# A change to a kernel

A Trainium2 kernel in raw Bass. Each change is traced through the code before it is run; then its result is given, and at the end why.

## The inputs

From the reference program:

~~~python
D_MODEL = 1024
BATCH = 1
SEQ = 1024
DEPTH = 1
N_MIXERS = 2
EPS = 1e-6
GDN_QK_HEADS = 8
GDN_V_HEADS = 16
GDN_HEAD_DIM = 128
GDN_CONV = 4
GDN_CHUNK = 64
GDN_QK_W = GDN_QK_HEADS * GDN_HEAD_DIM
GDN_V_W = GDN_V_HEADS * GDN_HEAD_DIM
GDN_CONV_W = 2 * GDN_QK_W + GDN_V_W
GDN_IN = GDN_CONV_W + GDN_V_W + 2 * GDN_V_HEADS
NSA_HEADS = 16
NSA_GROUPS = 4
NSA_HPG = NSA_HEADS // NSA_GROUPS
NSA_HEAD_DIM = 64
NSA_CMP_LEN = 32
NSA_CMP_STRIDE = 16
NSA_SLC_LEN = 64
NSA_TOP_K = 8
NSA_WINDOW = 512
NSA_QBLOCK = 128
NSA_Q_W = NSA_HEADS * NSA_HEAD_DIM
NSA_KV_W = NSA_GROUPS * NSA_HEAD_DIM
NSA_IN = 2 * NSA_Q_W + 6 * NSA_KV_W + 3 * NSA_HEADS
REL_BUCKETS = 32
REL_MAX_DIST = 128
NEG_INF = -1e30
N_HEADS_A = 4
HEAD_DIM_A = 64
W_A = N_HEADS_A * 2 * HEAD_DIM_A
N_HEADS_B = 4
HEAD_DIM_B = D_MODEL // 8
W_B = N_HEADS_B * HEAD_DIM_B
CONV_W = 4
Q_BLOCK = 128
MLSTM_CHUNK = 64
N_IN = 4 * W_A + 5 * W_B + 2 * N_HEADS_B + 2 * D_MODEL
_drawn_inputs = setup_inputs
def setup_inputs(seed=0):
    out = dict(first_inputs(seed))
    for name, value in second_inputs(seed + 1).items():
        if name != "x":
            out[name + "_2"] = value
    return out
def setup_inputs(seed=0):
    import zlib
    import numpy as np
    out = dict(_drawn_inputs(seed))
    spreads = {}
    factors = {'ada_b': 3.06}
    for name, (base, spread) in spreads.items():
        noise = np.random.default_rng([zlib.crc32(name.encode()), seed]).standard_normal(out[name].shape)
        drawn = base * np.exp(spread * noise) if base else spread * noise
        out[name] = jnp.asarray(drawn.astype(out[name].dtype))
    for name, factor in factors.items():
        out[name] = (out[name] * factor).astype(out[name].dtype)
    return out
~~~

## The kernel

This version passes the check below. Parts that the changes do not touch are left out, as marked.

~~~python
from contextlib import ExitStack
import numpy as np
import concourse.bass as bass
from concourse import mybir
F32 = mybir.dt.float32
F32R = mybir.dt.float32r
ALU = mybir.AluOpType
ACT = mybir.ActivationFunctionType
AX = mybir.AxisListType.X
P = 128
D = 1024
T = 1024
KD = D // P
NT = T // P
HALF = 512
EPS = 1e-6
QK_HEADS = 8
V_HEADS = 16
# ... lines 19 to 33 left out
def stage_norm(nc, ctx, io, keep):
    own = ExitStack()
    with own:
        def sb(name, shape, dt=F32):
            return own.enter_context(nc.sbuf_tensor(name, shape, dt))
        def ps(name):
            return own.enter_context(nc.psum_tensor(name, [P, HALF], F32))
        sem = nc.alloc_semaphore
# ... lines 42 to 57 left out
        h_hi, h_lo = keep["h_hi"], keep["h_lo"]
# ... lines 59 to 62 left out
        const_in = keep["const_in"]
        eps_set = keep["eps_set"]
# ... lines 65 to 80 left out
        def sync(sp, first_weights, next_weights, constants):
            sp.dma_start(cond[:], io["c"].broadcast_to([P, D])).then_inc(cond_in, 16)
            for dst, src in ((keep["ones"], io["ones"]), (keep["ident"], io["ident"])):
                sp.dma_start(dst[:], src).then_inc(const_in, 16)
            for k in range(KD):
                sp.dma_start(x_sb[:, k, :], io["xT"][:, k, :]).then_inc(x_in[k], 16)
            for dst, src in ((ada_b, io["ada_b"]), (g_col, io["norm_g"])):
                sp.dma_start(dst[:], src).then_inc(small_in, 16)
# ... lines 89 to 101 left out
        def scalar(act):
# ... lines 103 to 112 left out
            for i in range(2):
                nc.scalar.activation(rinv[:, i * HALF:(i + 1) * HALF], ps_ss[i][:], ACT.Ln,
                                     scale=1.0 / D, bias=keep["eps"][:, 0:1]).then_inc(ln_done, 1)
# ... lines 116 to 126 left out
        def tensor(pe, pieces):
            pe.wait_ge(const_in, 32)
            for j in range(KD // 2):
                pe.wait_ge(pair_done, j + 1)
                for i in range(2):
                    last = nc.tensor.matmul(ps_ss[i][:], keep["ones"][:], sq[:, 2 * j % 4, i * HALF:(i + 1) * HALF],
# ... lines 133 to 141 left out
        def vector(dve, split):
# ... lines 143 to 158 left out
            nc.vector.memset(keep["eps"][:], EPS).then_inc(eps_set, 1)
# ... lines 160 to 180 left out
        def vector_gate(dve):
# ... lines 182 to 185 left out
            nc.vector.tensor_tensor(keep["gate"][:], sums[:, 2 * KD:3 * KD], ada_b[:, 2 * KD:3 * KD], ALU.add
# ... lines 187 to 189 left out
N_CONV = [4] * QK_HEADS + [0]
Z_SHARE = (0, 2, 2, 1, 2, 1, 2, 1, 5)
CARRIED = (3, 5, 7)
JOB_AT = [1 + sum(N_CONV[:i]) + sum(Z_SHARE[:i]) for i in range(QK_HEADS + 2)]
SLOTS = NT + 2
AHEAD = 10
def plan(i):
# ... lines 197 to 204 left out
    def finish(s):
# ... lines 206 to 215 left out
        if j == 1 and N_CONV[i]:
            for m, (square, total, scale) in enumerate(((1, 5, 6), (7, 11, 14), (17, 22, 23), (24, 28, 30))):
                w = (m // 2, m % 2)
                behind.append((square, ("nsquare",) + w))
# ... lines 220 to 258 left out
    ahead = i < QK_HEADS
# ... lines 260 to 295 left out
def stage_deltanet(nc, ctx, io, keep, norm):
    own = ExitStack()
    with own:
        def sb(name, shape, dt=F32):
            return own.enter_context(nc.sbuf_tensor(name, shape, dt))
        def ps(name):
            return own.enter_context(nc.psum_tensor(name, [P, HALF], F32))
        sem = nc.alloc_semaphore
        h_hi, h_lo, ident, ones = keep["h_hi"], keep["h_lo"], keep["ident"], keep["ones"]
        w_raw, w_hi, w_lo, tri, conv_w, adt = (keep[n] for n in ("w_raw", "w_hi", "w_lo", "tri", "conv_w", "adt"))
# ... lines 306 to 314 left out
        U = sb("U", [P, NT, 2, P])
        AL = sb("AL", [P, BLK, BLK])
        UL = sb("UL", [P, BLK, BLK])
        lane_tmp = sb("lane_tmp", [P, 256])
        TD = sb("TD", [P, 2 * NT, 2 * BLK])
        PM = sb("PM", [P, 2 * NT, 2 * BLK])
        nsq = PM[:].rearrange("p u t -> p (u t)")[:, 0:HALF]
        nrm = [PM[:].rearrange("p u t -> p (u t)")[:, HALF:2 * HALF], sb("nrm", [P, HALF])[:]]
        S = sb("S", [P, 2, P])
        Dl = sb("Dl", [P, 2, P])
        vn = sb("vn", [P, 2, P])
        oT = sb("oT", [P, 2, 2, P])
        cols = sb("cols", [P, NT, 64])
        eg = sb("eg", [P, NT, V_HEADS])
        nbe = sb("nbe", [P, NT, V_HEADS])
        edl = sb("edl", [P, NT, 2])
        gl = sb("gl", [P, NT, 2])
        qbias = sb("qbias", [P, 2])
        p_job = [ps("p_job0"), ps("p_job1")]
        p_mone, p_mtwo, p_turn, p_pre = ps("p_mone"), ps("p_mtwo"), ps("p_turn"), ps("p_pre")
        p_head = [ps("p_head0"), ps("p_head1")]
        p_query = [p_mone, p_mtwo]
        grow = vb[:].rearrange("p a b c -> p (a b c)")[:, 0:T]
        gt0 = vb[:].rearrange("p a b c -> p (a b c)")[:, T:2 * T]
        gt1 = kd[:].rearrange("p a b c -> p (a b c)")[:, 0:T]
        N_IT = QK_HEADS + 1
        N_JOBS = JOB_AT[-1]
        plans = [plan(i) for i in range(N_IT)]
        cst = sem("b_cst")
        w_in = sem("b_w_in"); w_hi_done = sem("b_w_hi"); w_lo_done = sem("b_w_lo")
        half_done = sem("b_half"); evac_done = sem("b_evac"); conv_step = sem("b_conv")
        pad_set = sem("b_pad"); silu_done = sem("b_silu")
        nsq_done = sem("b_nsq"); nss_done = sem("b_nss"); nln = sem("b_nln"); nexp = sem("b_nexp"); nmul = sem("b_nmul")
        z_stored = [sem("b_zst0"), sem("b_zst1")]
        g_act = sem("b_gact"); g_dve = sem("b_gdve"); g_pe = sem("b_gpe"); g_out = sem("b_gout")
        rows_in = sem("b_rows")
        diff_done = sem("b_diff"); mask_done = sem("b_mask"); decay_done = sem("b_decay"); dbeta_done = sem("b_dbeta")
        edge_dve = sem("b_edged"); edge_act = sem("b_edgea"); gl_done = sem("b_gl"); qexp = sem("b_qexp"); qd_done = sem("b_qd")
        gram_ready = sem("b_gram"); gram_used = sem("b_gramu")
        v_ready = sem("b_vr"); vb_done = sem("b_vb"); k_ready = sem("b_kr"); kd_done = sem("b_kd")
        relayed = sem("b_relay"); al_in = sem("b_alin"); eye_in = sem("b_eyein"); lane_done = sem("b_lane")
        turned = sem("b_turned"); ul_out = sem("b_ulout"); diag_in = sem("b_diag"); u_zero = sem("b_uzero")
# ... lines 357 to 363 stand in the diff
        Uu = U[:].rearrange("p c a t -> p (c a) t")
        atu = at[:].rearrange("p c a t -> p (c a) t")
        TL = AL
        def job(i, j):
            return JOB_AT[i] + j
        def conv_dst(i, j):
            return (qv[:, 0, :], kT[:, i % 2, :], qv[:, 1, :], qv[:, 2, :])[j]
        def slot(i, c):
            return (NT * i + c) % SLOTS
        def gams(i, b):
            return gam[:, slot(i, 2 * b):slot(i, 2 * b) + 2]
        def job_bank(J, h):
            return (p_mone, p_mtwo)[h] if J == 1 else p_job[h]
        def k_bank(p):
            return p_job[1] if p else p_mone
        def z_head(i, j):
            return job(i, j) - 1 - sum(N_CONV[:i + (j >= 0)])
        def first_right(J):
            return [i for i in range(2, N_IT) if J == JOB_AT[i] - (i in CARRIED)]
        def before(J):
            i = max(i for i in range(N_IT) if JOB_AT[i] <= J)
            return i, J - JOB_AT[i]
        def blk(n):
            return slice(n * BLK, (n + 1) * BLK)
        def grid(bank, lo, hi, w, n0, n1):
            return bank[lo:hi, 0:(n1 - n0) * w].rearrange("p (u t) -> p u t", t=w)
        with nc.Block() as block:
            @block.sync
            def _(sp):
                def load(J):
                    if J >= 1:
                        sp.wait_ge(w_lo_done, J)
                    sp.dma_start(w_raw[:], io["w1"][J]).then_inc(w_in, 16)
                def constants():
                    for dst, src in ((tri[:], io["tri"]), (conv_w[:], io["conv_w"]),
                                     (adt[32:48, 0:2], io["adt"])):
                        sp.dma_start(dst, src).then_inc(cst, 16)
                norm["sync"](sp, load, lambda: load(2), constants)
                for i in range(N_IT):
                    g = i - 1
                    for s in plans[i]:
                        if s[0] == "weights" and 2 < job(i, s[1]) + 2 < N_JOBS:
                            load(job(i, s[1]) + 2)
                        elif s[0] == "bcast":
                            if i == 0:
                                sp.wait_ge(g_dve, 11)
                                sp.wait_ge(g_act, 5)
                                sp.dma_start(io["grows"][0:V_HEADS, :], grow[0:V_HEADS, :]).then_inc(g_out, 16)
                                sp.dma_start(io["grows"][V_HEADS:2 * V_HEADS, :], grow[32:48, :]).then_inc(g_out, 16)
# ... lines 413 to 418 left out
                            for kind in range(2):
                                for a in range(2):
                                    r = kind * V_HEADS + 2 * i + a
# ... lines 422 to 425 left out
                            sp.wait_ge(gram_used, 2 * (4 * p + b) + 1)
                            if p >= 1:
                                sp.wait_ge(al_in, 16 * p)
                            for n in range(NB):
                                first = n * 2 * NT + 4 * b
                                sp.dma_start(io["a_lanes"][first:first + 4].rearrange("u s t -> s u t"),
                                             atu[blk(n), 4 * b:4 * b + 4, blk(n)]).then_inc(relayed, 16)
                        elif s[0] == "lanes_in":
                            if g >= 1:
                                sp.wait_ge(ul_out, 32 * g)
                            sp.dma_start(UL[0:LANES], io["eye"]).then_inc(eye_in, 16)
                            sp.wait_ge(relayed, 16 * 4 * NB * (g + 1))
                            sp.dma_start(AL[0:LANES], io["a_lanes"]).then_inc(al_in, 16)
                        elif s[0] == "lanes_out":
                            sp.wait_ge(lane_done, N_LANE * (g + 1))
                            if g >= 1:
                                sp.wait_ge(diag_in, N_DIAG * g)
                            sp.dma_start(io["u_lanes"], UL[0:LANES]).then_inc(ul_out, 16)
                            sp.wait_ge(turned, g + 1)
                            sp.dma_start(io["t_lanes"], TL[0:LANES]).then_inc(ul_out, 16)
                        elif s[0] == "diag_in":
                            if g >= 1:
                                sp.wait_ge(solve_ready, 2 * NT * g)
                            else:
                                sp.wait_ge(u_zero, 2)
                            sp.wait_ge(ul_out, 32 * (g + 1))
                            for n in range(NB - 1):
                                cut = blk(1) if n == 1 else blk(0)
                                sp.dma_start(TD[blk(n), :, cut], io["t_lanes"][n * 2 * NT:(n + 1) * 2 * NT].rearrange(
                                    "u t s -> t u s")).then_inc(diag_in, 16)
                            for n in range(NB):
                                sp.dma_start(Uu[blk(n), :, blk(n)], io["u_lanes"][n * 2 * NT:(n + 1) * 2 * NT].rearrange(
                                    "u s t -> s u t")).then_inc(diag_in, 16)
                        elif s[0] == "zstore":
                            J = job(i, s[1])
                            sp.wait_ge(evac_done, 2 * J + 2)
                            sp.dma_start(io["z_scr"][z_head(i, s[1])], pre[:, J % 2, TAPS - 1:]
                                         ).then_inc(z_stored[z_head(i, s[1]) % 2], 16)
                        elif s[0] == "write":
                            g, c = i - 1, s[1]
                            sp.wait_ge(o_done, NT * g + c + 1)
                            sp.dma_start(io["o_scr"][2 * g:2 * g + 2, :, c * P:(c + 1) * P].rearrange("a p t -> p a t"),
# ... lines 468 to 474 stand in the diff
                nc.gpsimd.memset(U[:], 0.0).then_inc(u_zero, 1)
                nc.gpsimd.memset(TD[:], 0.0).then_inc(u_zero, 1)
                pool.wait_ge(cst, 48)
                for i in range(N_IT):
                    g = i - 1
                    for s in plans[i]:
                        if s[0] == "decay":
                            b = s[2]
                            pool.wait_ge(diff_done, 4 * i + b + 1)
                            x = gams(i, b).rearrange("p a b c -> p (a b) c")
                            nc.gpsimd.tensor_tensor(x, x, bc(tri[:], 1, 4), ALU.add).then_inc(mask_done, 1)
                        elif s[0] == "dexp":
                            b = s[2]
                            pool.wait_ge(decay_done, 4 * i + b + 1)
                            if i >= 1:
                                pool.wait_ge(merge_ready, 4 * g + 3)
                            else:
                                pool.wait_ge(rows_in, 64)
                            for a in range(2):
                                last = nc.gpsimd.tensor_tensor(
                                    at[:, 2 * b:2 * b + 2, a, :], gams(i, b)[:, :, a, :],
                                    rows[:, 0, a, 2 * b * P:(2 * b + 2) * P].rearrange("p (c t) -> p c t", c=2),
                                    ALU.mult)
                                if a == 1:
                                    last.then_inc(dbeta_done, 1)
                        elif s[0] == "queries":
                            pool.wait_ge(qexp, s[1] + 1)
                            pool.wait_ge(nmul, 4 * (s[1] + 1))
                            nc.gpsimd.tensor_tensor(qd[:], qd[:], bc(qv[:, 0, :], 1, 2), ALU.mult).then_inc(qd_done, 1)
            @block.scalar
            def _(act):
                def evac(J, h, func=ACT.Copy):
                    act.wait_ge(half_done, 2 * J + h + 1)
                    nc.scalar.activation(pre[:, J % 2, TAPS - 1 + h * HALF:TAPS - 1 + (h + 1) * HALF], job_bank(J, h)[:],
                                         func).then_inc(evac_done, 1)
                norm["scalar"](act)
                def first_tap(i, j):
                    nc.scalar.activation(conv_dst(i, j), pre[:, job(i, j) % 2, 0:T], ACT.Copy,
                                         scale=conv_w[:, i, j, 0:1]).then_inc(conv_step, 1)
                act.wait_ge(cst, 48)
                nc.scalar.preload_act_table_set(EXP_LN)
                nc.scalar.activation(adt[32:48, 0:1], adt[32:48, 0:1], ACT.Exp).then_inc(g_act, 1)
# ... lines 517 to 532 left out
                for i in range(N_IT):
                    g = i - 1
                    for s in plans[i]:
# ... lines 536 to 572 left out
                        elif s[0] == "nsquare":
                            w, h = s[1:]
                            m = 4 * i + 2 * w + h
                            src = (qv[:, 0, :] if w == 0 else kT[:, i % 2, :])[:, h * HALF:(h + 1) * HALF]
# ... lines 577 to 583 left out
                            nc.scalar.activation(nsq, src, ACT.Square).then_inc(nsq_done, 1)
                        elif s[0] == "norm":
# ... lines 586 to 592 left out
                            nc.scalar.activation(nrm[m % 2], p_pre[:], ACT.Ln, bias=keep["eps"][:, 0:1]).then_inc(nln, 1)
# ... lines 594 to 617 left out
                        elif s[0] == "merge":
                            q = s[1]
                            act.wait_ge(merge_ready, 4 * g + q + 1)
                            if q == 0:
                                act.wait_ge(nmul, 4 * min(i + 1, QK_HEADS))
# ... lines 623 to 642 left out
                        elif s[0] == "write":
# ... lines 644 to 646 left out
                            if m >= 2:
                                act.wait_ge(o_stored[c % 2], 16 * (m // 2))
# ... lines 649 to 799 left out
            def _(dve):
# ... lines 801 to 818 left out
                def tap(i, j, q):
                    dst = conv_dst(i, j)
                    dve.wait_ge(conv_step, 16 * i + 4 * j + q)
                    nc.vector.scalar_tensor_tensor(dst, pre[:, job(i, j) % 2, q:q + T], conv_w[:, i, j, q:q + 1], dst,
                                                   ALU.mult, ALU.add).then_inc(conv_step, 1)
                dve.wait_ge(cst, 48)
# ... lines 825 to 841 left out
                for i in range(N_IT):
                    g = i - 1
                    for s in plans[i]:
# ... lines 845 to 853 left out
                        elif s[0] == "norm":
                            w, h = s[1:]
                            m = 4 * i + 2 * w + h
                            src = (qv[:, 0, :] if w == 0 else kT[:, i % 2, :])[:, h * HALF:(h + 1) * HALF]
                            dve.wait_ge(nexp, m + 1)
                            nc.vector.tensor_tensor(src, src, nrm[m % 2], ALU.mult).then_inc(nmul, 1)
# ... lines 860 to 937 left out
                        elif s[0] == "merge":
                            q = s[1]
                            dve.wait_ge(merge_ready, 4 * g + q + 1)
                            if q == 0:
                                dve.wait_ge(nmul, 4 * min(i + 1, QK_HEADS))
# ... lines 943 to 983 left out
def stage_out(nc, io, keep, own):
    if True:
        def sb(name, shape, dt=F32):
            return own.enter_context(nc.sbuf_tensor(name, shape, dt))
        sem = nc.alloc_semaphore
        h_hi, h_lo, ones, eps, ident = (keep[n] for n in ("h_hi", "h_lo", "ones", "eps", "ident"))
        y2_hi = sb("y2_hi", [P, V_HEADS - KD - 2, T], F32R)
        y2_lo = sb("y2_lo", [P, V_HEADS - KD - 2, T], F32R)
        next_hi, next_lo = keep["m_hi"], keep["m_lo"]
        x1 = sb("x1", [P, KD, T])
        W3 = 3 * P
        w_raw = keep["m_raw"][:].rearrange("p (q c) -> p q c", q=2)
        w_hi = sb("wo_hi", [P, 2, W3], F32R)
        w_lo = sb("wo_lo", [P, 2, W3], F32R)
        ob = sb("ob", [P, 3, T])
        zb = sb("zb", [P, 3, T])
        sq = sb("sq3", [P, 2, T])
        sq_hi, sq_lo = (part[:, V_HEADS - KD - 4:V_HEADS - KD - 2, :] for part in (y2_hi, y2_lo))
        ones_r = sb("ones_r", [P, P], F32R)
        rinv = sb("rinv3", [P, T])
        nw = sb("nw", [P, 1])
        fg = sb("fg", [P, KD])
        np_col = sb("np_col", [P, KD])
        fn = sb("fn", [P, KD])
        both = sb("both", [P, KD])
        p_out = [own.enter_context(nc.psum_tensor(f"p_out{i}", [P, HALF], F32)) for i in range(6)]
        p_ss = [own.enter_context(nc.psum_tensor(f"p_ss{i}", [P, HALF], F32)) for i in range(2)]
        p_s2 = p_out[4:6]
        rin2 = ob[:, 0, :]
        eps2 = sb("eps2", [P, 1])
        total = ob[:, 1:3, :]
        hn = [zb[:, q, :] for q in range(3)]
        def y(part, n):
            low, middle, high = ((h_hi, next_hi, y2_hi), (h_lo, next_lo, y2_lo))[part]
            if n < KD:
                return low[:, n, :]
            return middle[:, n - KD, :] if n < KD + 2 else high[:, n - KD - 2, :]
        cst = sem("c_cst"); x_in = sem("c_x"); o_in = [sem(f"c_o{q}") for q in range(3)]; z_in = [sem(f"c_z{q}") for q in range(3)]
        sq_done = sem("c_sq"); sqhi_done = sem("c_sqhi"); sqlo_done = sem("c_sqlo"); ones_set = sem("c_ones"); ss_done = sem("c_ss"); ln_done = sem("c_ln"); rinv_done = sem("c_rinv")
        gz_done = sem("c_gz"); y_done = sem("c_y"); yhi_done = sem("c_yhi"); ylo_done = sem("c_ylo")
        w_in = [sem("c_w0"), sem("c_w1")]; whi_done = sem("c_whi"); wlo_done = sem("c_wlo"); w_used = sem("c_wu")
        bank_used = sem("c_bank")
        sq2 = sem("c_sq2"); ss2 = sem("c_ss2"); ln2 = sem("c_ln2"); ri2 = sem("c_ri2")
        hh = sem("c_hh"); hhi = sem("c_hhi"); hlo = sem("c_hlo"); fn_set = sem("c_fn"); both_set = sem("c_both"); added = sem("c_add"); rt_ready = sem("c_rt"); rc_done = sem("c_rc"); x1_out = sem("c_x1o")
# ... lines 1028 to 1035 stand in the diff
                sp.dma_start(ob[:, m % 3, :], io["o_scr"][m]).then_inc(o_in[m % 3], 16)
            def load_w(m):
                q, n = steps[m]
                c0, cn = first_ch[q] * P, CH_PASS[q] * P
                if m >= 2:
                    sp.wait_ge(wlo_done, m - 1)
# ... lines 1042 to 1053 stand in the diff
                load_w(m)
            sp.wait_ge(wlo_done, len(steps))
            next_load(0)
            for k in range(KD):
                if k == first_ch[2]:
                    next_load(1)
                sp.wait_ge(bank_used, 2 * (k + 1))
                sp.dma_start(io["x1_scr"][k], x1[:, k, :]).then_inc(x1_out, 16)
            next_load(2)
            sp.wait_ge(x1_out, 16 * KD)
            sp.wait_ge(hlo, KD)
            sp.wait_ge(rc_done, 2)
        def scalar(act):
            def squares(k):
                act.wait_ge(both_set, 5)
                act.wait_ge(bank_used, 2 * (k + 1))
                for r in range(2):
                    if 2 <= k < KD - 1:
                        act.wait_ge(added, 2 * (k - 2) + r + 1)
                    elif k < 2:
                        act.wait_ge(ylo_done, V_HEADS)
                        act.wait_ge(ss_done, V_HEADS)
                    dst = total[:, r, :] if k == 0 else zb[:, r, :] if k == KD - 1 else sq[:, r, :]
                    nc.scalar.activation(dst, x1[:, k, :], ACT.Square,
                                         scale=(1.0 if r else both[:, k:k + 1])).then_inc(sq2, 1)
            nc.scalar.preload_act_table_set(EXP_LN)
            def square(n):
                act.wait_ge(o_in[n % 3], 16 * (n // 3 + 1))
                if n >= 2:
                    act.wait_ge(ss_done, n - 1)
# ... lines 1084 to 1095 stand in the diff
                    act.wait_ge(y_done, n)
                for i in range(2):
                    nc.scalar.activation(rinv[:, i * HALF:(i + 1) * HALF], p_ss[i][:], ACT.Ln,
                                         scale=1.0 / DH, bias=eps[:, 0:1]).then_inc(ln_done, 1)
                act.wait_ge(ln_done, 2 * n + 2)
                nc.scalar.activation(rinv[:], rinv[:], ACT.Exp, scale=-0.5).then_inc(rinv_done, 1)
                if n + 2 < V_HEADS:
                    square(n + 2)
                act.wait_ge(y_done, n + 1)
                nc.scalar.activation(y(0, n), zb[:, n % 3, :], ACT.Copy).then_inc(yhi_done, 1)
            for k in range(KD):
                squares(k)
            act.wait_ge(ss2, 1)
            for i in range(2):
                nc.scalar.activation(rin2[:, i * HALF:(i + 1) * HALF], p_s2[i][:], ACT.Ln, scale=1.0 / D,
                                     bias=eps2[:, 0:1]).then_inc(ln2, 1)
            act.wait_ge(ln2, 2)
            nc.scalar.activation(rin2, rin2, ACT.Exp, scale=-0.5).then_inc(ri2, 1)
            for k in range(KD):
                act.wait_ge(hh, k + 1)
                nc.scalar.activation(h_hi[:, k, :], hn[k % 3], ACT.Copy).then_inc(hhi, 1)
                if k == 1:
                    act.wait_ge(y_done, V_HEADS)
                    act.wait_ge(ss2, 2)
                    for i in range(2):
                        nc.scalar.activation(rinv[:, i * HALF:(i + 1) * HALF], p_ss[i][:], ACT.Ln, scale=1.0 / D,
                                             bias=eps[:, 0:1]).then_inc(ln2, 1)
                if k == 2:
                    act.wait_ge(ln2, 4)
                    nc.scalar.activation(rinv[:], rinv[:], ACT.Exp, scale=-0.5).then_inc(ri2, 1)
            act.wait_ge(rt_ready, 1)
            for i in range(2):
                nc.scalar.activation(keep["rin_col"][:, 4 * i:4 * i + 4], p_ss[i][:, 0::P], ACT.Copy
                                     ).then_inc(rc_done, 1)
            act.wait_ge(x1_out, 16 * KD)
            act.wait_ge(rc_done, 2)
        def tensor(pe, next_pieces):
            def sums(n):
                pe.wait_ge(sqlo_done, n + 1)
                if n >= 1:
                    pe.wait_ge(ln_done, 2 * n)
                for i in range(2):
                    cut = slice(i * HALF, (i + 1) * HALF)
# ... lines 1139 to 1144 left out
            def final_sums(r, part):
                bank = (p_s2, p_ss)[r]
                src = (total, sq, zb)[part]
                if part == 0:
                    pe.wait_ge(added, 2 * (KD - 3) - 1 + r)
                    pe.wait_ge(ln_done, 2 * V_HEADS)
# ... lines 1151 to 1153 left out
                for i in range(2):
                    last = nc.tensor.matmul(bank[i][:], ones[:], src[:, r, i * HALF:(i + 1) * HALF],
# ... lines 1156 to 1158 left out
            for m, (q, n) in enumerate(steps):
                if q == 2 and n == V_HEADS - 1:
# ... lines 1161 to 1164 left out
                for c in range(CH_PASS[q]):
                    if q == 0 and c == 2 and n + 2 < V_HEADS:
                        sums(n + 2)
                    hi, lo = w_hi[:, m % 2, c * P:(c + 1) * P], w_lo[:, m % 2, c * P:(c + 1) * P]
                    for i in range(2):
# ... lines 1170 to 1175 left out
                        last = nc.tensor.matmul(bank[:], lo, y(0, n)[:, cut], start=False,
                                                stop=(n == V_HEADS - 1))
# ... lines 1178 to 1191 left out
                next_pieces(k)
        def vector(dve, next_split):
            def drain(q):
                dve.wait_ge(w_used, V_HEADS * (q + 1))
                dve.wait_ge(x_in, 16)
                for c in range(CH_PASS[q]):
                    ch = first_ch[q] + c
                    for i in range(2):
                        cut = slice(i * HALF, (i + 1) * HALF)
                        nc.vector.scalar_tensor_tensor(x1[:, ch, cut], p_out[2 * c + i][:],
                                                       keep["gate"][:, ch:ch + 1], x1[:, ch, cut],
                                                       ALU.mult, ALU.add).then_inc(bank_used, 1)
            def low(k):
                dve.wait_ge(hhi, k + 1)
                nc.vector.tensor_tensor(h_lo[:, k, :], hn[k % 3], h_hi[:, k, :].bitcast(F32),
                                        ALU.subtract).then_inc(hlo, 1)
            def add_squares(k):
                for r in range(2):
                    dve.wait_ge(sq2, 2 * k + r + 1)
                    if k >= 2:
                        dve.wait_ge(added, 2 * (k - 2) + r + 1)
                    nc.vector.tensor_tensor(total[:, r, :], total[:, r, :], sq[:, r, :], ALU.add
                                            ).then_inc(added, 1)
            def split(m):
                q = steps[m][0]
                cn = CH_PASS[q] * P
                dve.wait_ge(w_in[m % 2], 16 * (m // 2 + 1))
                if m >= 2:
                    dve.wait_ge(w_used, m - 1)
                nc.vector.tensor_copy(w_hi[:, m % 2, 0:cn], w_raw[:, m % 2, 0:cn]).then_inc(whi_done, 1)
                dve.wait_ge(whi_done, m + 1)
                nc.vector.tensor_tensor(w_lo[:, m % 2, 0:cn], w_raw[:, m % 2, 0:cn],
                                        w_hi[:, m % 2, 0:cn].bitcast(F32), ALU.subtract).then_inc(wlo_done, 1)
            def gated(n):
                z = zb[:, n % 3, :]
                dve.wait_ge(o_in[n % 3], 16 * (n // 3 + 1))
                dve.wait_ge(z_in[n % 3], 16 * (n // 3 + 1))
                nc.vector.scalar_tensor_tensor(z, ob[:, n % 3, :], nw[:, 0:1], z,
                                               ALU.mult, ALU.mult).then_inc(gz_done, 1)
            def low_square(n):
                dve.wait_ge(sqhi_done, n + 1)
                if n >= 2:
                    dve.wait_ge(ss_done, n - 1)
                nc.vector.tensor_tensor(sq_lo[:, n % 2, :], sq[:, n % 2, :], sq_hi[:, n % 2, :].bitcast(F32),
                                        ALU.subtract).then_inc(sqlo_done, 1)
            nc.vector.tensor_copy(ones_r[:], ones[:]).then_inc(ones_set, 1)
            dve.wait_ge(cst, 48)
            nc.vector.tensor_tensor(fn[:], fg[:], np_col[:], ALU.mult).then_inc(fn_set, 1)
            nc.vector.memset(eps2[:], EPS * EPS).then_inc(both_set, 1)
            nc.vector.tensor_tensor(both[:], fg[:], fg[:], ALU.mult).then_inc(both_set, 1)
            dve.wait_ge(both_set, 2)
            nc.vector.tensor_scalar_add(both[:], both[:], EPS).then_inc(both_set, 1)
            dve.wait_ge(fn_set, 1)
            low_square(0)
            gated(0)
            low_square(1)
            for m, (q, n) in enumerate(steps):
                if q == 0:
                    z = zb[:, n % 3, :]
                    dve.wait_ge(gz_done, n + 1)
                    dve.wait_ge(rinv_done, n + 1)
                    nc.vector.tensor_tensor(z, z, rinv[:], ALU.mult).then_inc(y_done, 1)
                split(m)
                if q == 0:
                    if n + 2 < V_HEADS:
                        low_square(n + 2)
                    dve.wait_ge(yhi_done, n + 1)
                    nc.vector.tensor_tensor(y(1, n), z, y(0, n).bitcast(F32), ALU.subtract).then_inc(ylo_done, 1)
                    if n + 1 < V_HEADS:
                        gated(n + 1)
                elif n == 0:
                    drain(q - 1)
                elif q == 2 and n % 2 and 1 <= n // 2 < first_ch[2]:
                    add_squares(n // 2)
            dve.wait_ge(w_used, 2 * V_HEADS + KD + 2)
            next_split(0)
            drain(len(CH_PASS) - 1)
            next_split(1)
            dve.wait_ge(ri2, 1)
            dve.wait_ge(bank_used, 2 * KD)
            dve.wait_ge(sq2, 2 * KD)
            dve.wait_ge(ss2, 2)
            for k in range(KD):
                if k >= 3:
                    dve.wait_ge(hlo, k - 2)
                nc.vector.scalar_tensor_tensor(hn[k % 3], x1[:, k, :], fn[:, k:k + 1], rin2,
                                               ALU.mult, ALU.mult).then_inc(hh, 1)
                if k:
                    low(k - 1)
            low(KD - 1)
            dve.wait_ge(x1_out, 16 * KD)
            dve.wait_ge(rc_done, 2)
# ... lines 1284 to 1359 left out
def stage_mix(nc, io, keep, own):
    if True:
        def sb(name, shape, dt=F32):
            return own.enter_context(nc.sbuf_tensor(name, shape, dt))
        def ps(name, n=HALF):
            return own.enter_context(nc.psum_tensor(name, [P, n], F32))
        sem = nc.alloc_semaphore
        h_hi, h_lo, ident, ones = keep["h_hi"], keep["h_lo"], keep["ident"], keep["ones"]
        DV = DH + 1
        w_raw, w_hi, w_lo = keep["m_raw"], keep["m_hi"], keep["m_lo"]
# ... lines 1370 to 1421 left out
        cst = sem("d_cst"); lq_in = sem("d_lq")
# ... lines 1423 to 1466 left out
        def sync(sp, next_load):
            for dst, src in ((tri[:], io["tri"]), (conv_w[:], io["conv_w2"]), (bif[0:4, :], io["bif"])):
                sp.dma_start(dst, src).then_inc(cst, 16)
# ... lines 1470 to 1519 left out
        def scalar(act):
# ... lines 1521 to 1533 left out
            for i in range(N_IT):
                g = i - 1
                o, n = order[i]
                for s in plans[i]:
# ... lines 1538 to 1571 left out
                    elif s[0] == "silu":
                        dst = (qb, kb)[s[1]][:, i % 2, :]
                        act.wait_ge(conv_step, 8 * i + 4 * (s[1] + 1))
                        nc.scalar.activation(dst, dst, ACT.Silu).then_inc(silu_done, 1)
# ... lines 1576 to 1609 left out
                    elif s[0] == "cols":
# ... lines 1611 to 1614 left out
                        src = bank[:].rearrange("p (t c) -> p t c", c=P)
                        cut = slice(4 * h, 4 * h + 4)
                        if w == 0:
                            if g >= 1:
                                act.wait_ge(app_ready, NT * g)
                            nc.scalar.activation(va[:, cut, :], src, ACT.Copy).then_inc(cols_done, 1)
                        elif w == 1:
# ... lines 1622 to 1624 left out
                            nc.scalar.activation(v1[:, cut, 0:P], src, ACT.Copy).then_inc(cols_done, 1)
# ... lines 1626 to 1657 left out
        def tensor(pe):
            for i in range(N_IT):
                g = i - 1
                o, n = order[i]
                for s in plans[i]:
# ... lines 1663 to 1673 left out
                    elif s[0] == "cols":
# ... lines 1675 to 1684 left out
                        src = (vaT[:], vbT[:], kb[:, g % 2, :])[w]
                        for t in range(4):
                            last = nc.tensor.transpose(p_t[o[s] % 2][:, t * P:(t + 1) * P],
                                                       src[:, (4 * h + t) * P:(4 * h + t + 1) * P], ident[:])
# ... lines 1689 to 1751 left out
        def vector(dve):
# ... lines 1753 to 1761 left out
            dve.wait_ge(cst, 48)
# ... lines 1763 to 1795 left out
            for i in range(N_IT):
                g = i - 1
                o, n = order[i]
                for s in plans[i]:
                    if s[0] == "weights" and 3 < s[1] + 1:
                        split(dve, s[1] + 1)
                    elif s[0] == "tap":
                        j, q = s[1:]
                        base = 8 * i + 4 * j
                        dst = (qb, kb)[j][:, i % 2, :]
                        if q == 0:
# ... lines 1807 to 1809 left out
                            nc.vector.tensor_scalar(dst, pre[:, 0:T], conv_w[:, i, j, 0:1], None,
                                                    ALU.mult).then_inc(conv_step, 1)
                        else:
                            dve.wait_ge(conv_step, base + q)
                            nc.vector.scalar_tensor_tensor(dst, pre[:, q:q + T], conv_w[:, i, j, q:q + 1], dst,
# ... lines 1815 to 1911 left out
def stage_merge(nc, io, keep, own, mix):
    if True:
        def sb(name, shape, dt=F32):
            return own.enter_context(nc.sbuf_tensor(name, shape, dt))
        def ps(name):
            return own.enter_context(nc.psum_tensor(name, [P, HALF], F32))
        sem = nc.alloc_semaphore
        h_hi, h_lo, ident, ones, eps = (keep[n] for n in ("h_hi", "h_lo", "ident", "ones", "eps"))
# ... lines 1920 to 1923 left out
        w_raw = [keep["m_raw"][:], e_raw[:]]
        w_hi, w_lo = keep["m_hi"], keep["m_lo"]
# ... lines 1926 to 1935 left out
        cst = sem("e_cst"); nys = sem("e_nys"); in_a = [sem("e_ina0"), sem("e_ina1")]; in_g = sem("e_ing")
# ... lines 1937 to 1959 left out
        def sync(sp):
            sp.dma_start(ny[:], io["norm_y"]).then_inc(cst, 16)
# ... lines 1962 to 2001 left out
        def scalar(act):
            def square(n):
                if n < HA:
                    act.wait_ge(in_a[n % 2], 16 * (n // 2 + 1))
                else:
                    act.wait_ge(ob_done, n - HA + 1)
                if n >= 1:
                    act.wait_ge(ss_done, n)
                nc.scalar.activation(sq[:], ab[:, n % 2, :], ACT.Square).then_inc(sq_done, 1)
            def gate(J, dst):
                G = J if J < KD else KD + MERGE_JOBS[J][1]
                act.wait_ge(job_done, J + 1)
                for i in range(2):
                    nc.scalar.activation(dst[:, i * HALF:(i + 1) * HALF], banks[2 * (G % 2) + i][:],
# ... lines 2016 to 2022 left out
            square(0)
            for n in range(NY):
# ... lines 2025 to 2033 left out
                if n + 1 < NY:
                    square(n + 1)
# ... lines 2036 to 2149 left out
        def vector(dve):
# ... lines 2151 to 2174 left out
            dve.wait_ge(cst, 16)
# ... lines 2176 to 2227 left out
            for t in range(NT):
# ... lines 2229 to 2231 left out
                for i in range(2):
                    c = slice(i * HALF, (i + 1) * HALF)
                    last = nc.vector.scalar_tensor_tensor(fin[t % 2][:, c], banks[4 + 2 * (t % 2) + i][:],
                                                          keep["rin_col"][:, t:t + 1], fgr[:, c],
# ... lines 2236 to 2250 left out
def stage_after(nc, ctx, io, keep):
    first, second, third = ExitStack(), ExitStack(), ExitStack()
    with ExitStack() as front:
        for name, shape, dt in (("m_raw", [P, KD * P], F32), ("m_hi", [P, 2, KD * P], F32R),
                                ("m_lo", [P, 2, KD * P], F32R)):
            keep[name] = front.enter_context(nc.sbuf_tensor(name, shape, dt))
        with first:
            out = stage_out(nc, io, keep, first)
        with second:
            mix = stage_mix(nc, io, keep, second)
        with third:
            merge = stage_merge(nc, io, keep, third, mix)
# ... lines 2263 to 2319 left out
def _layout(inputs):
    a = {k: np.asarray(v) for k, v in inputs.items()}
    qk, vw = QK_HEADS * DH, V_HEADS * DH
    first = [[(0, 2 * qk + 2 * vw, 16), (32, 2 * qk + 2 * vw + 16, 16)]]
    conv = []
    for g in range(QK_HEADS + 1):
        if g < QK_HEADS:
# ... lines 2327 to 2336 left out
    second += [[(0, at2[name] + head * P, P)] for name, head in MIX_LIST[1:]]
    win2, cqk = a["w_in_2"][0], a["conv_qk_2"][0]
    gate0 = gates2 + 2 * HB
    ga = _tiles(win2, [[(0, gate0 + c * P, P)] for c in range(KD)])
    gb = _tiles(win2, [[(0, gate0 + D + c * P, P)] for c in range(KD)])
    wab = np.concatenate([_tiles(a["w_a_2"][0], [[(0, c * P, P)] for c in range(KD)]),
                          _tiles(a["w_b_2"][0], [[(0, c * P, P)] for c in range(KD)])], axis=2)
    m = {
        "xT": a["x"][0].transpose().reshape(KD, P, T).transpose(1, 0, 2),
        "c": a["c"].reshape(1, D),
        "ada_w": a["ada_w"][0][:, 0:2 * D].reshape(D, 2, KD, P).transpose(2, 3, 1, 0),
        "ada_g": a["ada_w"][0][:, 2 * D:].reshape(D, KD, P).transpose(1, 2, 0),
        "ada_b": _col(a["ada_b"][0]),
        "norm_g": _col(a["norm_g"][0]),
        "w1": _tiles(a["gdn_w_in"][0], first),
        "conv_w": np.stack([np.stack([cw[:, c:c + P].transpose() for c in own], axis=1) for own in conv], axis=1),
        "norm_w": _col(a["gdn_norm_w"][0]),
        "w_out": a["gdn_w_out"][0],
        "final_g": _col(a["final_g"]),
        "final_row": a["final_g"].reshape(1, D),
        "norm_pre": _col(a["norm_pre_2"][0]),
        "w2": _tiles(win2, second),
        "conv_w2": np.stack([np.stack([cqk[:, i * P:(i + 1) * P].transpose(),
                                       cqk[:, wb + i * P:wb + (i + 1) * P].transpose()], axis=1)
                             for i in range(HB)], axis=1),
        "bif": np.stack([a["b_if_2"][0, HB:], a["b_if_2"][0, :HB]], axis=1),
        "lq": a["lambda_qk_2"].reshape(1, 4 * DA),
        "w3": np.stack([{"ga": ga, "gb": gb, "ab": wab}[what][c] for what, c in MERGE_JOBS]),
        "norm_y": np.concatenate([_col(a["norm_a_2"][0]), _col(a["norm_b_2"][0])], axis=1),
        "w_out2": a["w_out_2"][0],
        "norm_post": a["norm_post_2"],
        "adt": np.stack([a["gdn_a_log"][0], a["gdn_dt_bias"][0]], axis=1),
    }
    m.update(_constants())
    return {k: np.ascontiguousarray(v) for k, v in m.items()}
def build(nc, io):
    with ExitStack() as ctx:
        def sb(name, shape, dt=F32):
            return ctx.enter_context(nc.sbuf_tensor(name, shape, dt))
        keep = {
            "ident": sb("ident", [P, P]), "ones": sb("ones", [P, P]), "eps": sb("eps", [P, 1]),
            "gate": sb("gate", [P, KD]), "rin_col": sb("rin_col", [P, NT]),
# ... lines 2379 to 2384 stand in the diff
                                    ("w_lo", [P, 2, KD * P], F32R), ("tri", [P, P], F32),
                                    ("conv_w", [P, QK_HEADS, 4, TAPS], F32), ("adt", [P, 3], F32)):
                keep[name] = front.enter_context(nc.sbuf_tensor(name, shape, dt))
            stage_deltanet(nc, ctx, io, keep, stage_norm(nc, ctx, io, keep))
        stage_after(nc, ctx, io, keep)
SCRATCH = {
    "grows": (2 * V_HEADS, T),
    "a_lanes": (LANES, BLK, BLK),
    "u_lanes": (LANES, BLK, BLK),
    "t_lanes": (LANES, BLK, BLK),
    "z_scr": (V_HEADS, P, T),
    "o_scr": (V_HEADS, P, T),
    "x1_scr": (KD, P, T),
    "mrows": (2 * HB, T),
    "g_scr": (3 * HB, P, T),
    "a_scr": (HA + HB, P, T),
}
def kernel(**inputs):
    import concourse.bacc as bacc
    from concourse.bass_utils import run_bass_kernel_spmd
    arrays = _layout(inputs)
    nc = bacc.Bacc("TRN2", target_bir_lowering=False, num_devices=1)
    io = {}
    for name, a in arrays.items():
        io[name] = nc.dram_tensor("in_" + name, a.shape, F32, kind="ExternalInput").ap()
    for name, shape in SCRATCH.items():
        io[name] = nc.dram_tensor(name, shape, F32, kind="Internal").ap()
    io["out"] = nc.dram_tensor("out_x", (T, D), F32, kind="ExternalOutput").ap()
    build(nc, io)
    r = run_bass_kernel_spmd(nc, [{"in_" + name: a for name, a in arrays.items()}], core_ids=[0])
    return r.results[0]["out_x"].reshape(1, T, D)
~~~

## The check

Each version is built for the chip and then run in the instruction-level simulator with its race detector on. The run must end, and the outputs must be finite and agree with the reference within bounds. A version can fail by a data race, a semaphore race, a deadlock, NaN or inf, wrong values, a read of memory that it has not written, or a refusal by the build. The simulator fills memory that was never written with NaN and refuses most reads of bytes that still belong to an earlier tile.

## Change 1, to the kernel above

~~~diff
--- before.py
+++ after.py
@@ -357,7 +357,7 @@
         merge_ready = sem("b_mready"); merge_act = sem("b_mact"); merge_dve = sem("b_mdve")
         read_ready = sem("b_read"); d_done = sem("b_d"); solve_ready = sem("b_solve"); vn_done = sem("b_vn")
         write_ready = sem("b_write"); state_ready = sem("b_state"); s_done = sem("b_s"); o_done = sem("b_o")
-        o_stored = [sem("b_os0"), sem("b_os1")]
+        o_stored = [sem("b_os0"), keep["o_stored"]]
         N_LANE = 2 * (BLK - 1)
         N_DIAG = 16 * (2 * NB - 1)
         N_ACT, N_DVE = 5, 4
@@ -468,7 +468,7 @@
                                          oT[:, c % 2]).then_inc(o_stored[c % 2], 16)
                 for q in range(2):
                     sp.wait_ge(z_stored[q], 16 * V_HEADS // 2)
-                    sp.wait_ge(o_stored[q], 16 * QK_HEADS * NT // 2)
+                sp.wait_ge(o_stored[0], 16 * QK_HEADS * NT // 2)
             @block.gpsimd
             def _(pool):
                 pool.wait_ge(norm["gate_set"], 1)
@@ -1028,8 +1028,6 @@
         steps = [(q, n) for q in range(len(CH_PASS)) for n in range(V_HEADS)]
         first_ch = [sum(CH_PASS[:q]) for q in range(len(CH_PASS))]
         def sync(sp, next_load):
-            for dst, src in ((nw, io["norm_w"]), (fg, io["final_g"]), (np_col, io["norm_pre"])):
-                sp.dma_start(dst[:], src).then_inc(cst, 16)
             def load_o(m):
                 if m >= 3:
                     sp.wait_ge(gz_done, m - 2)
@@ -1042,12 +1040,16 @@
                 sp.dma_start(w_raw[:, m % 2, 0:cn], io["w_out"][n * P:(n + 1) * P, c0:c0 + cn]
                              ).then_inc(w_in[m % 2], 16)
             load_o(0)
+            load_o(1)
+            sp.wait_ge(keep["o_stored"], 16 * QK_HEADS * NT // 2)
+            for dst, src in ((nw, io["norm_w"]), (fg, io["final_g"]), (np_col, io["norm_pre"])):
+                sp.dma_start(dst[:], src).then_inc(cst, 16)
             for m in range(len(steps)):
                 if m < V_HEADS:
                     if m >= 3:
                         sp.wait_ge(ylo_done, m - 2)
                     sp.dma_start(zb[:, m % 3, :], io["z_scr"][m]).then_inc(z_in[m % 3], 16)
-                if m + 1 < V_HEADS:
+                if 2 <= m + 1 < V_HEADS:
                     load_o(m + 1)
                 if m == 6:
                     sp.dma_start(x1[:], io["xT"]).then_inc(x_in, 16)
@@ -1084,12 +1086,12 @@
                 nc.scalar.activation(sq[:, n % 2, :], ob[:, n % 3, :], ACT.Square).then_inc(sq_done, 1)
                 act.wait_ge(sq_done, n + 1)
                 nc.scalar.activation(sq_hi[:, n % 2, :], sq[:, n % 2, :], ACT.Copy).then_inc(sqhi_done, 1)
+            square(0)
+            square(1)
             act.wait_ge(both_set, 3)
             nc.scalar.activation(both[:], both[:], ACT.Ln).then_inc(both_set, 1)
             act.wait_ge(both_set, 4)
             nc.scalar.activation(both[:], both[:], ACT.Exp, scale=0.5).then_inc(both_set, 1)
-            square(0)
-            square(1)
             for n in range(V_HEADS):
                 act.wait_ge(ss_done, n + 1)
                 if n >= 1:
@@ -2379,6 +2381,7 @@
             "h_hi": sb("h_hi", [P, KD, T], F32R), "h_lo": sb("h_lo", [P, KD, T], F32R),
             "const_in": ctx.enter_context(nc.semaphore("const_in")),
             "eps_set": ctx.enter_context(nc.semaphore("eps_set")),
+            "o_stored": ctx.enter_context(nc.semaphore("o_stored")),
         }
         with nc.cleanup_on_exit(), ExitStack() as front:
             for name, shape, dt in (("w_raw", [P, KD * P], F32), ("w_hi", [P, 2, KD * P], F32R),
~~~

### Trace

1. Hunks in order.
 - `o_stored[1]` becomes `keep["o_stored"]`.
 - The final sync waits drop `o_stored[1]` and keep both `z_stored` waits and `o_stored[0]`.
 - In stage_out sync, the `nw`, `fg`, `np_col` loads move below `load_o(0)`, `load_o(1)` and a new wait for 16·8·8/2 = 512.
 - The loop's `load_o` starts at m+1 = 2.
 - `square(0)` and `square(1)` move ahead of the `both_set` waits.
 - `build` creates `keep["o_stored"]` in `ctx`.

2. Semaphore count. Stores number 8·8 = 64, and the odd chunks give 32·16 = 512, so the moved wait is reachable. The semaphore is owned by `ctx`, outside `cleanup_on_exit` and `front`, so its handle outlives the first stage. The wait asks for the full total, so no partial increment of a later DMA can meet it.

3. Do the early `load_o(0)` and `load_o(1)` read finished rows of `o_scr`? They read rows 0 and 1, written at g=0. Before refilling the odd `oT` slot for m=63, ACT runs `act.wait_ge(o_stored[c % 2], 16 * (m // 2))`, that is 496. Sync then waits `o_done` 64 before issuing the last store. All 31 earlier odd stores have therefore landed. Store 63 writes rows 14 and 15, disjoint from rows 0 and 1. Rows 14 and 15 are loaded after the 512 wait.

4. Load sequence: 0 and 1 before the loop; m=0 gives m+1=1, skipped; m=1 loads 2; m=14 loads 15. Each row is loaded once. `load_o(3)` still waits `gz_done` 1. The `o_in` counts stay 16·(n//3+1).

5. Deadlock through the moved squares? `square(0)` and `square(1)` need `o_in[0]`, `o_in[1]` at 16, and neither has n >= 2. `both_set` 3 comes from DVE after `cst` 48, and DVE does not need ACT before it. ACT then makes `both_set` 4 and 5. No cycle appears.

6. What remains in flight at the stage change? Only store 63, a DMA reading `oT[:, 1]`; nothing waits for its last increment until the 512 wait. A DMA's data is known finished only at its full semaphore count, as the Trainium skill's "DMA: Bandwidth & Descriptors" states. Which bytes of stage_out fall on that slot?

7. Offsets per partition above the persistent tensors, in the older stage. `front` holds w_raw 4096, w_hi 8192, w_lo 8192, tri 512, conv_w 512, adt 12: 21516. The nine lines before `U` are left out; uses imply pre 8216, qv 12288, kT 8192, gam 10240, at 8192, rows 16384, qd 8192, vb 8192, kd 8192: 88088. With BLK = 32 (inferred from PM needing 1024 elements), U 8192, AL and UL 8192, lane_tmp 1024, TD and PM 8192, nrm 2048, S, Dl, vn 3072 add 30720. `oT` starts at 140324 and slot 1 covers 141348 to 142372.

8. Is that estimate plausible? Adding cols 2048, eg and nbe 1024, small columns about 136, and about 66.6 thousand persistent bytes gives about 212.2 thousand, just under the usable space of about 212,800. The inferred shapes fill the memory almost exactly.

9. Offsets in stage_out: m_raw, m_hi, m_lo 20480; y2_hi, y2_lo to 69632; x1 to 102400; wo_hi, wo_lo to 108544; ob to 120832; zb to 133120; sq to 141312; ones_r to 141824; rinv to 145920.

10. The early `ob` loads (below 120832) and the moved squares, writing `sq` (ends 141312) and `sq_hi` in y2_hi, stay below 141348. `rinv` overlaps the slot, but its Ln needs `ss_done`, hence `sqlo_done`, hence DVE past `dve.wait_ge(cst, 48)`; the `cst` loads are issued after the 512 wait. That write is ordered.

11. `ones_r` at 141312 to 141824 overlaps slot 1 from 141348. Its writer is `nc.vector.tensor_copy(ones_r[:], ones[:])`, which stands before `dve.wait_ge(cst, 48)`. Formerly the sync wait on `o_stored[1]` before the block ended covered it. Now no printed wait orders the DVE write after store 63's read. Rounding adt and pre up to 32 bytes moves the slot by under 30 bytes and keeps the overlap.

12. `eps2`, `both`, `fn`, the `zb` loads and w_raw loads all follow the 512 wait directly or through `cst`.

13. Ranking: the counts and DRAM rows hold. The single exposed access is the ungated `ones_r` copy against the last `oT[:, 1]` store. The addresses rest on inferred shapes and the block assembly is left out, so some doubt remains. The forecast is a data race.

Verdict before the run: it fails with a data race (chance of passing: 30 in 100).

### Result

The version read memory that it had not written, or went out of bounds.

~~~text
RuntimeError: Attempt to read data for sbuf tensor oT (id: 51) accessed memory that's potentially conflicting with
  - ones_r (line 987, 
~~~

## Trying a fix

Step 11 found it: the ungated `ones_r` copy meets the last `oT[:, 1]` store. The message, cut after `line 987`, pairs `oT` (id 51) with `ones_r`; 987 is the `return` of stage_out's `sb`. The repair puts the copy behind `dve.wait_ge(cst, 48)`, reached only after the 512 wait.

~~~diff
--- before.py
+++ after.py
@@ -1237,6 +1237,6 @@
                 nc.vector.tensor_tensor(sq_lo[:, n % 2, :], sq[:, n % 2, :], sq_hi[:, n % 2, :].bitcast(F32),
                                         ALU.subtract).then_inc(sqlo_done, 1)
+            dve.wait_ge(cst, 48)
             nc.vector.tensor_copy(ones_r[:], ones[:]).then_inc(ones_set, 1)
-            dve.wait_ge(cst, 48)
             nc.vector.tensor_tensor(fn[:], fg[:], np_col[:], ALU.mult).then_inc(fn_set, 1)
             nc.vector.memset(eps2[:], EPS * EPS).then_inc(both_set, 1)
~~~

The three `cst` loads are issued after the 512 wait, so the copy now follows the store's read of `oT`. No count or size changes. Those loads need nothing from DVE, so no cycle arises, and `low_square(0)` already stood behind the same wait. The early `sq` writes end, by the trace's inferred offsets, only 36 bytes below slot 1. A left-out early write or a different offset is the remaining risk. Chance of passing: 88 in 100.

The patched version passed the check.

The pass confirms that holding the `ones_r` copy back closes the reported conflict; the inferred offsets stay unproven, and the patched version was not run on a chip. The patch cures the fault and keeps the whole change. It gives up the copy's overlap with the last store and with the three `cst` loads, for which the copy itself has no need. A DVE wait for 512 on `keep["o_stored"]` before the copy would order it after the store alone; that form was not run.

## Why change 1 failed

Before the change, `sp.wait_ge(o_stored[q], 16 * QK_HEADS * NT // 2)` kept the copy behind the last store's read by holding the end of the first stage; the lines that join the stages' blocks are left out. In stage_out's sync that wait does not hold the Vector queue. The message shows what was refused: a read for `oT` met memory that conflicts with `ones_r`.

On a chip nothing orders the pair either, so ones could enter row 14; not run.

The trace in hindsight. Step 13 went wrong, in its last sentence: "The forecast is a data race." Step 11 had the right pair, but step 13 assumed that an unordered write and read must be reported as a race. The writer belongs to a new tensor on freed `oT` bytes, and the check's list of failures has an entry apart from the data race, "a read of memory that it has not written". The printed copy waits for nothing, while the store pays DMA start-up, so the order copy first, DMA read second was the one to weigh.

The recount of the sums agrees: 140324 for `oT`, 141348 for its slot 1, 141312 for `ones_r`, 512 for the wait, 496 before the last refill. The shapes behind the first sum are inferred, as the trace said. The pass of the patched version shows no second fault behind the first.

To carry over. When a wait for an outgoing DMA is moved past the point where its buffer is freed, list every write of the next stage, by an engine or by a DMA, that is not ordered after the moved wait or otherwise after that DMA's completion, and compare its bytes with that buffer. A write that lands first makes the late DMA read another tensor's bytes, which this checker may report as a conflicting read instead of a race.
